# A change to a kernel

A Trainium2 kernel in raw Bass. Each change is traced through the code before it is run; then its result is given, and at the end why.

## The inputs

From the reference program:

~~~python
D_MODEL = 1024
BATCH = 1
SEQ = 512
DEPTH = 2
N_MIXERS = 2
ROPE_THETA = 10000.0
EPS = 1e-6
Q_BLOCK = 128
NEG_INF = -1e30
MAX_POS_OFFSET = 1024
DA_HEAD_DIM = 64
DA_HEADS = D_MODEL // (2 * DA_HEAD_DIM)
MLA_HEADS = 16
MLA_NOPE = 64
MLA_ROPE = 32
MLA_V = 64
MLA_Q_RANK = 384
MLA_KV_RANK = 256
N_GROUPS = 4
EXPERTS_PER_GROUP = 8
TOP_K = 2
EXPERT_FF = 256
kernel_name = "hybrid_diffattn_mla_hmoe_adaln"
~~~

The reference program's inputs, by name, type and shape:

~~~text
x: float32 [1, 512, 1024]
c: float32 [1, 1024]
positions: int32 [1, 512]
ada_w: float32 [2, 1024, 6144]
ada_b: float32 [2, 6144]
norm_mix: float32 [2, 1024]
norm_ffn: float32 [2, 1024]
da_w_qkv: float32 [1, 1024, 3072]
da_q_norm: float32 [1, 64]
da_k_norm: float32 [1, 64]
da_lambda_q1: float32 [1, 64]
da_lambda_k1: float32 [1, 64]
da_lambda_q2: float32 [1, 64]
da_lambda_k2: float32 [1, 64]
da_subln: float32 [1, 128]
da_w_o: float32 [1, 1024, 1024]
mla_w_in: float32 [1, 1024, 672]
mla_q_a_norm: float32 [1, 384]
mla_kv_a_norm: float32 [1, 256]
mla_w_uq: float32 [1, 384, 1536]
mla_w_ukv: float32 [1, 256, 2048]
mla_q_nope_norm: float32 [1, 64]
mla_q_pe_norm: float32 [1, 32]
mla_k_nope_norm: float32 [1, 64]
mla_k_pe_norm: float32 [1, 32]
mla_w_o: float32 [1, 1024, 1024]
moe_w_group: float32 [2, 1024, 4]
moe_b_group: float32 [2, 4]
moe_w_router: float32 [2, 1024, 32]
moe_b_router: float32 [2, 4, 8]
moe_w1: float32 [2, 4, 8, 1024, 256]
moe_w3: float32 [2, 4, 8, 1024, 256]
moe_w2: float32 [2, 4, 8, 256, 1024]
~~~

## The kernel

This version passes the check below. Parts that the changes do not touch are left out, as marked.

~~~python
import math
from contextlib import ExitStack
import concourse.bass as bass
from concourse import mybir
F32 = mybir.dt.float32
BF16 = mybir.dt.bfloat16
I32 = mybir.dt.int32
U32 = mybir.dt.uint32
F16 = mybir.dt.float16
ALU = mybir.AluOpType
ACT = mybir.ActivationFunctionType
AX = mybir.AxisListType
P = 128
D = 1024
S = 512
T = S // P
C = D // P
# ... lines 18 to 28 left out
G, EPG, E, FF = 4, 8, 32, 256
CAP = 64
PAIRS = E // 2
OVER = 2 * CAP
LEVELS = -(-(S - CAP) // OVER)
TAILS = 2 * S // CAP
NPAIR = PAIRS + TAILS
LAST = PAIRS - 1
BETWEEN = 9
# ... lines 38 to 45 left out
RING = 6
BANKS = 3
ADA_SLOTS = (4, 5, 12, 13)
FIRST_SLOTS = (4, 5, 12, 13, 14, 15, 0, 1)
NH = 512
TRI_STEP = S - P
TRI = (T - 1) * TRI_STEP + S
V_SHIFT, V_SCALE, V_GATE = 0, 1, 2
# ... lines 54 to 60 left out
        self.eng, self.sem, self.n = eng, sem, 0
    def link(self, instruction):
        self.n += 1
        instruction.then_inc(self.sem, 1)
        self.eng.wait_ge(self.sem, self.n)
# ... lines 66 to 83 left out
def wait(eng, sem, value):
    if isinstance(value, int) and value <= 0:
        return
    eng.wait_ge(sem, value)
def ada_after(n):
    before = AHEAD + sum(2 if m % 3 < 2 else 1 for m in range(n))
# ... lines 90 to 115 left out
def build(nc, A, out):
    stack = ExitStack()
    with stack:
# ... lines 119 to 122 left out
        def sem(name):
            if name not in sems:
                sems[name] = enter(nc.semaphore("s_" + name))
            return sems[name]
# ... lines 127 to 135 left out
        RV = sb("RV", [P, 4096])
        RQK = sb("RQK", [P, RING * UNIT])
        PS = sb("PS", [P, 3072])
        GM = sb("GM", [P, D])
        GF = sb("GF", [P, D])
        ident = sb("ident", [P, P])
# ... lines 142 to 180 left out
        MODC = sm(2, 6, C)
        GC = sm(4, C)
# ... lines 183 to 199 left out
        wslot = sm(NPAIR)
# ... lines 201 to 220 left out
        OT = view(RA, 0, C, S)
# ... lines 222 to 241 left out
        xg = [view(RV, 1024 * b, D) for b in range(2)]
        xo = view(GM, 0, D)
        xgT = [view(RV, 2048 + 1024 * b, C, P) for b in range(2)]
        ysb = [view(PS, 1024 * b, D) for b in range(2)]
        sil = view(PS, 2048, FF)
        hid = view(PS, 2048 + FF, 2, P)
        hidT = view(PS, 2048 + 2 * FF, 2, P)
# ... lines 249 to 256 left out
        iota_p, starts, steps1 = scratch(PS, P), scratch(PS, NPAIR), scratch(PS, NPAIR)
# ... lines 258 to 270 left out
        hotn = scratch(PS, 2, 2 * T, NPAIR)
        gate_, s1, rank, spot, slotf, over_rank = (scratch(PS, T), scratch(PS, T), scratch(PS, T, E), scratch(PS, T, E),
                                                   scratch(PS, 2 * T), scratch(PS, T, E))
        cnt, extra, cum, incl, base = scratch(PS, E), scratch(PS, E), scratch(PS, E), scratch(PS, 2, E), scratch(PS, E)
        step1, empty, second, tailf = scratch(PS, 2 * T), scratch(PS, NPAIR), scratch(PS, NPAIR), scratch(PS, 1 + TAILS)
        assert at[0] <= 2048
        hotp = view(GM, 0, 2 * T, P)
        def turned(a, t):
# ... lines 279 to 289 left out
        PP = [enter(nc.psum_tensor(f"PP{n}", [P, 2, NH], F32)) for n in range(4)]
        PB = [PP[n // 2][:, n % 2, :] for n in range(8)]
        streams = ring_plan(A)
        plan, arrival, fills, holder = [], [{}, {}], [0] * (BANKS * RING), [None] * (BANKS * RING)
        first_slot, moe_holder = [], []
        for l in range(2):
            now = []
            for key, src, k, slot, free in streams[l]:
                fills[slot] += 1
                now.append((src, k, slot, holder[slot]))
                arrival[l][key] = (slot, 16 * fills[slot])
                holder[slot] = free
            plan.append(now)
            first_slot.append((slot + 1) % RING)
            moe_holder.append(list(holder))
# ... lines 305 to 310 stand in the diff
        s_w = [sem(f"w{s}") for s in range(BANKS * RING)]
        w1 = [A["moe_w1"][l].rearrange("g e (p c) f -> (g e) p (c f)", c=C) for l in range(2)]
        w3 = [A["moe_w3"][l].rearrange("g e (p c) f -> (g e) p (c f)", c=C) for l in range(2)]
        w2 = [A["moe_w2"][l].rearrange("g e (p c) d -> (g e) p (c d)", c=FF // P) for l in range(2)]
        def stored(l, n):
            turn = first_slot[l] if n % BANKS == RING_BANK else 0
            return lambda k: bank[n % BANKS][:, (turn + k) % RING, :]
        block = enter(nc.Block())
        @block.sync
        def _(sp):
            def load_x(src, t):
                sp.dma_start(X[:, t, :], src[t * P:(t + 1) * P, :]).then_inc(sem(f"xl{t}"), 16)
            def stream(l):
                for n, (src, k, slot, held) in enumerate(plan[l]):
                    if l == 0 and 2 <= n < 2 + T:
                        load_x(A["x"][0], n - 2)
                    if l == 1 and n == 0:
                        sp.wait_ge(sem("xl1"), 32)
                    if l == 1 and n == 3:
                        for t in range(2, T):
                            sp.dma_start(Y[t], y_rows[0][t]).then_inc(sem(f"xl{t}"), 16)
                    if l == 1 and n == 6:
                        sp.wait_ge(sem("xc"), T)
                    if held:
                        sp.wait_ge(sem(held[0]), held[1])
                    cols = src.shape[-1]
                    dst = unit(slot)[:, 0:k * cols].rearrange("p (k n) -> p k n", k=k)
                    sp.dma_start(dst, src).then_inc(s_w[slot], 16)
            def free_scores(l, k):
                sp.wait_ge(sem("sc"), 32 * (l + 1))
            def free_ring(l, k):
                name, value = moe_holder[l][(first_slot[l] + k) % RING]
                sp.wait_ge(sem(name), value)
            def free_projected(l, k):
                if k < 2:
                    sp.wait_ge(*((sem("mla_kv"), 4 * T) if l else (sem("wo"), 2 * T)))
                elif k < 4:
                    sp.wait_ge(sem("lg"), T * (l + 1))
                else:
                    sp.wait_ge(*((sem("omla"), 8) if l else (sem("oe"), 32)))
            def experts(l, n, parts=range(6)):
                dst = stored(l, n)
                for k in parts:
                    w, e = (w1, w3, w2)[k // 2], n + PAIRS * (k % 2)
                    if n < BANKS:
                        (free_scores, free_ring, free_projected)[n](l, k)
# ... lines 357 to 362 stand in the diff
                    sp.wait_ge(sem("sc"), 32 + 8)
                    sp.wait_ge(sem("xw"), 16 * T)
                    for t in range(T):
                        load_x(x_d, t)
                for n in range(BETWEEN):
                    experts(l, n, (4, 5, 0, 1, 2, 3) if n == BANKS - 1 else range(6))
                sp.wait_ge(sem("ctl"), l + 1)
                tails = sp.value_load(CTL[0:1, 0:1], min_val=0, max_val=TAILS)
                def overflow(i, b):
                    j = 2 * i + b
                    e = sp.value_load(CTL[0:1, bass.ds(j + 1, 1)], min_val=0, max_val=E - 1)
                    for m, (w, pair_done, tile_done) in enumerate(((w1, "a", "oab"), (w3, "b", "oab"), (w2, "y", "oy"))):
                        if b or not isinstance(i, int):
                            sp.wait_ge(sem(f"{tile_done}{l}"), j)
                        else:
                            sp.wait_ge(sem(pair_done), PAIRS * l + BETWEEN - 1)
                        sp.dma_start(stored(l, BETWEEN + 1)(2 * m),
                                     w[l][bass.ds(e, 1)].rearrange("a p n -> p (a n)")).then_inc(sem(f"wt{l}"), 16)
                overflow_steps(sp, tails, overflow)
                experts(l, BETWEEN)
                experts(l, BETWEEN + 1, (1, 3, 5))
                with sp.If(0 < tails):
# ... lines 385 to 392 stand in the diff
            sp.wait_ge(sem("out"), 16 * T)
        @block.tensor
        def _(pe):
            mm = nc.tensor.matmul
            def take(l, *key):
                slot, value = arrival[l][key]
                pe.wait_ge(s_w[slot], value)
# ... lines 400 to 406 stand in the diff
                                               ident[:, :])
                last.then_inc(sem("xt"), 1)
            def modulated(k, t):
                pe.wait_ge(sem("hA"), 4 * k + t + 1)
                pe.wait_ge(sem("hD"), 4 * k + t + 1)
            def da_project():
                def turn(n):
# ... lines 414 to 416 left out
                    for h in range(4):
                        last = nc.tensor.transpose(PB[4][:, h * P:(h + 1) * P], YT[:, h * P:(h + 1) * P], ident[:, :])
                    last.then_inc(sem("dat"), 1)
                for hb in range(2):
                    for w in range(3):
                        us = [take(0, "qkv", 3 * hb + w, half) for half in range(2)]
                        for t in range(T):
# ... lines 424 to 427 left out
                            for c in range(C):
                                last = mm(PB[n % 4][:, :], HT[:, c, t * P:(t + 1) * P],
                                          us[c // 4][:, (c % 4) * NH:(c % 4 + 1) * NH], start=c == 0, stop=c == C - 1)
# ... lines 431 to 435 left out
            def keep_busy(bank, n):
                for _ in range(n):
                    mm(PB[bank][:, 0:P], ident[:, :], ident[:, :], start=True, stop=True)
            def scores(l, i, pair):
                g, t = divmod(i, T)
                L = (t + 1) * P
                for a in range(2):
                    o = PB[2 * pair + a]
                    if l == 0:
                        c = slice(DH * a, DH * (a + 1))
                        mm(o[:, 0:L], daq[c, g, t * P:L], dak[c, g, 0:L], start=True, stop=False)
                    else:
                        h = 2 * (g % 2) + a
                        mm(o[:, 0:L], mq[g // 2][0:QK, h, t * P:L], mk[g // 2][0:QK, h, 0:L],
                           start=True, stop=False)
                for a in range(2):
                    last = mm(PB[2 * pair + a][:, t * P:L], identb[:, :], maskb[:, :], start=False, stop=True)
# ... lines 453 to 456 left out
            def da_turn(i):
# ... lines 458 to 460 left out
                for k in range(t + 1):
                    last = nc.tensor.transpose(PB[4 + b][:, k * P:(k + 1) * P], pr[b][:, 0, k * P:(k + 1) * P], ident[:, :])
                last.then_inc(sem("tr"), 1)
            def da_values(i):
# ... lines 465 to 467 left out
                for k in range(t + 1):
                    last = mm(PB[6 + b][:, 0:P], aT[b][:, 0, k * P:(k + 1) * P], V[:, k, g * P:(g + 1) * P],
# ... lines 470 to 501 left out
            def project_out(l):
# ... lines 503 to 506 left out
                    pe.wait_ge(sem("on"), t + 1)
# ... lines 508 to 511 left out
                def product(t):
# ... lines 513 to 516 left out
                    for n in range(2):
                        for k in range(C):
                            last = mm(PB[2 * t + n][:, :], (OT, OTM)[l][:, k, t * P:(t + 1) * P],
                                      us[k // 2][:, (k % 2) * D + n * NH:(k % 2) * D + (n + 1) * NH],
                                      start=k == 0, stop=k == C - 1)
                        last.then_inc(sem("wo"), 1)
                def logits(t):
                    modulated(k1, t)
                    for c in range(C):
                        last = mm(PB[0][:, t * NR:(t + 1) * NR], HT[:, c, t * P:(t + 1) * P], WGR[:, c, :],
                                  start=c == 0, stop=c == C - 1)
# ... lines 528 to 547 left out
            def route(l):
# ... lines 549 to 552 left out
                mm(PB[6][:, 0:T * E], trib[:, :], Mb.rearrange("p t e -> p (t e)"), start=True, stop=False)
                for t in range(T - 1):
                    last = mm(ranks[:, t + 1:], onesb[:, :], Mb[:, t].unsqueeze(1).broadcast_to([P, T - 1 - t, E]),
                              start=False, stop=t == T - 2)
                last.then_inc(sem("rank"), 1)
                for t in range(T):
                    last = mm(PB[7][:, T * E:(T + 1) * E], onesb[:, :], Mb[:, t], start=t == 0, stop=t == T - 1)
                last.then_inc(sem("rank"), 1)
                keep_busy(3, 5)
                for h in range(2):
                    pe.wait_ge(sem("hotp"), 2 * l + h + 1)
                    for j in range(T * h, T * h + T):
                        last = mm(PB[2][:, 0:PAIRS], hot_place[:, j], hot_token[:, j], start=j == 0, stop=j == 2 * T - 1)
# ... lines 566 to 568 left out
            def weigh_places(l):
                pe.wait_ge(sem("hot"), l + 1)
                for j in range(2 * T):
                    last = mm(PB[7][:, 0:2 * NPAIR], hotp[:, j], hotn[:, :, j], start=j == 0, stop=j == 2 * T - 1)
                last.then_inc(sem("tab"), 1)
            def turn_rows(rows, done):
                for c in range(C):
                    last = nc.tensor.transpose(PB[c % 2][:, (c // 2) * P:(c // 2 + 1) * P], rows[:, c * P:(c + 1) * P], ident[:, :])
                last.then_inc(done, 1)
            def turn_pair(l, n):
                b, m = n % 2, PAIRS * l + n
                pe.wait_ge(sem(f"gath{b}"), 16 * (PAIRS // 2 * l + n // 2 + 1))
# ... lines 581 to 588 stand in the diff
                return last
            def turn_hidden(done):
                for c in range(2):
                    last = nc.tensor.transpose(PB[4][:, c * P:(c + 1) * P], hid[:, c, :], ident[:, :])
                last.then_inc(done, 1)
            def out_of_hidden(w, tiles):
                for m in range(2):
                    for c in range(2):
                        for s0, s1, e in tiles:
# ... lines 598 to 603 stand in the diff
                def arrived(k):
                    for e in range(2):
# ... lines 606 to 615 stand in the diff
                if n == 0:
                    weigh_places(l)
                if n < LAST:
                    turn_pair(l, n + 1)
# ... lines 620 to 625 stand in the diff
                out_of_hidden(w, tiles).then_inc(sem("y"), 1)
            def overflow_tile(l, i, b):
                j, tiles = 2 * i + b, ((0, OVER, 0),)
                w = stored(l, BETWEEN + 1)
                if not b and isinstance(i, int):
                    pe.wait_ge(sem("xA"), PAIRS * l + BETWEEN + 1)
                    pe.wait_ge(sem("xD"), PAIRS * l + BETWEEN + 1)
                    pe.wait_ge(sem("yD"), PAIRS * l + BETWEEN)
# ... lines 634 to 637 left out
                into_hidden(PB[2], 0, w, 0, tiles)
                into_hidden(PB[3], 0, w, 1, tiles).then_inc(sem(f"oab{l}"), 1)
# ... lines 640 to 642 left out
                out_of_hidden(w, tiles).then_inc(sem(f"oy{l}"), 1)
                pe.wait_ge(sem(f"oyD{l}"), j + 1)
            def mix(hot, b, t, banks):
                for m in range(2):
                    last = mm(PB[banks[m]][:, :], hot[:, t * P:(t + 1) * P], ysb[b][:, m * NH:(m + 1) * NH],
                              start=True, stop=True)
                return last
            def mix_last(l, t):
                pe.wait_ge(sem("yD"), PAIRS * (l + 1))
                wait(pe, sem("xc"), T * l + t - 1 if t >= 2 else 0)
# ... lines 653 to 659 stand in the diff
                tails = pe.value_load(CTL[0:1, 0:1], min_val=0, max_val=TAILS)
                def overflow(i, b):
                    overflow_tile(l, i, b)
                overflow_steps(pe, tails, overflow)
                for n in range(BETWEEN, PAIRS):
                    expert_step(l, n)
                for t in range(T if l else 0):
                    mix_last(1, t)
            def turn_latents(t):
# ... lines 669 to 673 left out
                for k in range(QRC + KVC):
                    o = PB[4][:, k * P:(k + 1) * P] if k < QRC else PB[5][:, (k - QRC) * P:(k - QRC + 1) * P]
                    last = nc.tensor.transpose(o, LT_[:, k * P:(k + 1) * P], ident[:, :])
                last.then_inc(sem("ltt"), 1)
            def latents():
                W = QR + KVR + ROPE
                def project(t, between=lambda: None):
                    wait(pe, sem("lev"), t - 1)
                    modulated(2, t)
                    for m, (c0, c1) in enumerate(((0, QR), (QR, W))):
                        for c in range(C):
                            last = mm(PB[2 * (t % 2) + m][:, 0:c1 - c0], HT[:, c, t * P:(t + 1) * P],
                                      us[c // 3][:, (c % 3) * W + c0:(c % 3) * W + c1], start=c == 0, stop=c == C - 1)
# ... lines 687 to 707 left out
            def mla():
                uq = [take(1, "uq", k) for k in range(QRC)]
                ukv = [take(1, "ukv", k) for k in range(KVC)]
                def project(n):
# ... lines 712 to 718 left out
                    for k in range(QRC):
                        last = mm(PB[2 * pair][:, 0:4 * QK], CT[:, k, t * P:(t + 1) * P],
# ... lines 721 to 786 left out
        def _(act):
# ... lines 788 to 795 left out
            def squares(k, t):
# ... lines 797 to 800 left out
                else:
                    act.wait_ge(sem("res"), 4 * (k // 2) + t + 1)
# ... lines 803 to 805 left out
                fn(view(PS, 0, D), X[:, t, :], ACT.Square, accum_out=ss[:, t:t + 1]).then_inc(sem("sq"), 1)
                act.wait_ge(sem("sq"), 4 * k + t + 1)
                fn(sd[:, t:t + 1], ss[:, t:t + 1], ACT.Sqrt, bias=eps, scale=1.0 / D).then_inc(sem("sd"), 1)
            def modulate(k, t):
# ... lines 810 to 812 left out
                for c in range(C // 2):
                    last = fn(HT[:, c, t * P:(t + 1) * P], PB[2 * t][:, c * P:(c + 1) * P], ACT.Identity,
                              bias=MODC[:, l, 3 * w + V_SHIFT, c:c + 1], scale=GC[:, k, c:c + 1])
# ... lines 816 to 822 left out
            def root(out_, in_, scale, s):
                fn(out_, in_, ACT.Sqrt, bias=eps, scale=scale).then_inc(sem(s), 1)
            def da_project():
                def turned(m):
# ... lines 827 to 830 left out
                    if w == 0:
                        fn(daq[:, 4 * hb:4 * hb + 4, t * P:(t + 1) * P], src, ACT.Identity).then_inc(sem("datev"), 1)
                    else:
                        fn(dak[:, 4 * hb:4 * hb + 4, t * P:(t + 1) * P], src, ACT.Identity).then_inc(sem("datev"), 1)
                for hb in range(2):
                    for w in range(3):
                        for t in range(T):
# ... lines 838 to 840 left out
                            if w == 2:
                                act.wait_ge(sem("daev"), n)
                                fn(V[:, t, hb * NH:(hb + 1) * NH], PB[n % 4][:, :], ACT.Identity).then_inc(sem("daev"), 1)
# ... lines 844 to 851 left out
            def exps(l, i, pair):
                t, b, n = i % T, i % 2, 32 * l + i
                L = (t + 1) * P
                dst = prm[i % 4] if l else pr[b]
# ... lines 856 to 862 left out
            def da_turned(i):
# ... lines 864 to 866 left out
                fn(aT[b][:, 0, 0:L], PB[4 + b][:, 0:L], ACT.Identity).then_inc(sem("datA"), 1)
            def mla_turned(i):
# ... lines 869 to 871 left out
                if mla_on_vector(i):
                    fn(turned(0, t), PB[4][:, 0:(t + 1) * P].rearrange("p (k q) -> p k q", k=t + 1),
                       ACT.Identity).then_inc(sem("tev"), 1)
                else:
                    fn(turned_pair(t), PP[2][:, :, 0:(t + 1) * P].rearrange("p a (k q) -> p a k q", k=t + 1),
                       ACT.Identity).then_inc(sem("tev"), 1)
            def da_attention():
                def output(i):
                    (g, t), b = divmod(i, T), i % 2
                    act.wait_ge(sem("av"), i + 1)
                    fn(OTOK[:, t, g * P:(g + 1) * P], PB[6 + b][:, 0:P], ACT.Identity,
                       scale=inv[:, i % 4, 0:1]).then_inc(sem("oe"), 1)
# ... lines 884 to 893 left out
            def output_norm(t):
# ... lines 895 to 898 left out
                fn(view(PS, 0, D), OTOK[:, t, :], ACT.Square).then_inc(sem("osq"), 1)
                act.wait_ge(sem("oss"), t + 1)
                root(hsd[:, 0, 8 * t:8 * t + 8], hss[:, 0, 8 * t:8 * t + 8], 1.0 / P, "osd")
            def output_turn(t):
                act.wait_ge(sem("ott"), t + 1)
                for half in range(2):
                    dst = OT[:, 4 * half:4 * half + 4, t * P:(t + 1) * P]
# ... lines 906 to 908 left out
            def latent_sums(t):
# ... lines 910 to 918 left out
                fn(sd[:, 6:7], ss[:, 6:7], ACT.Sqrt, bias=eps, scale=1.0 / ROPE).then_inc(sem("lsd"), 1)
# ... lines 920 to 936 left out
            def turn_latents(t):
                act.wait_ge(sem("ltt"), t + 1)
                for k in range(QRC):
                    last = fn(CT[:, k, t * P:(t + 1) * P], PB[4][:, k * P:(k + 1) * P], ACT.Identity, scale=qan[:, k:k + 1])
                last.then_inc(sem("ltevA"), 1)
            def mla():
                def project(n):
# ... lines 944 to 953 left out
                    fn(V[:, t, hb * 256:(hb + 1) * 256].rearrange("p (h x) -> p h x", h=4), kv[:, :, NOPE:],
                       ACT.Identity).then_inc(sem("msq"), 1)
                    act.wait_ge(sem("mss"), n + 1)
                    fn(hsd[:, b, 0:8], hss[:, b, 0:8], ACT.Ln, bias=eps, scale=1.0 / NOPE)
                    fn(hsd[:, b, 8:12], hss[:, b, 8:12], ACT.Ln, bias=eps, scale=1.0 / ROPE).then_inc(sem("msd"), 1)
                    act.wait_ge(sem("msd"), n + 1)
                    wait(act, sem("my"), n - 1)
                    fn(hrs[:, b, 0:12], hsd[:, b, 0:12], ACT.Exp, scale=-0.5).then_inc(sem("mrs"), 1)
                def queries_out(n):
# ... lines 963 to 966 left out
                    fn(mq[hb][0:QK, :, t * P:(t + 1) * P], PB[4][0:QK, :].rearrange("p (h q) -> p h q", h=4),
                       ACT.Identity, scale=qnc[0:QK, :]).then_inc(sem("mtev"), 1)
                def output(g):
                    act.wait_ge(sem("av"), 32 + 4 * g + 4)
                    fn(OTM[:, g, :], PB[6 + g % 2][:, :], ACT.Identity).then_inc(sem("omla"), 1)
# ... lines 972 to 994 left out
            def modulate_rows(l, b, done):
                for c in range(0, C, 2):
                    last = fn(xgT[b][:, c, :], PB[0][:, (c // 2) * P:(c // 2 + 1) * P], ACT.Identity,
                              bias=MODC[:, l, 3 + V_SHIFT, c:c + 1], scale=GC[:, 2 * l + 1, c:c + 1])
                last.then_inc(done, 1)
            def modulate_pair(l, n):
                m = PAIRS * l + n
# ... lines 1002 to 1007 stand in the diff
                fn(hidT, PB[4][:, 0:2 * P].rearrange("p (a q) -> p a q", a=2), ACT.Identity).then_inc(done, 1)
            def expert_step(l, n):
                m = PAIRS * l + n
                act.wait_ge(sem("a"), m + 1)
                wait(act, sem("hid"), m)
                gated(sem("sil"))
                act.wait_ge(sem("ht"), m + 1)
                wait(act, sem("y"), m)
                hidden_out(sem("hT"))
            def overflow_tile(l, i, b):
                j = 2 * i + b
                act.wait_ge(sem(f"oturn{l}"), 2 * j + 1)
                if not b and isinstance(i, int):
                    act.wait_ge(sem("b"), PAIRS * l + BETWEEN)
# ... lines 1022 to 1026 left out
            def load_rows(l):
                act.wait_ge(sem("rows"), l + 1)
                for b in range(2):
                    act.wait_ge(sem(f"scat{b}"), 16 * SCATS[b] * (l + 1))
# ... lines 1031 to 1037 stand in the diff
                act.wait_ge(sem("ctl"), l + 1)
                tails = act.value_load(CTL[0:1, 0:1], min_val=0, max_val=TAILS)
                def overflow(i, b):
                    overflow_tile(l, i, b)
                overflow_steps(act, tails, overflow)
                fn(sd[:, 7:8], eps, ACT.Silu)
                for n in range(BETWEEN, PAIRS):
                    expert_step(l, n)
                    if n < LAST:
                        modulate_pair(l, n + 1)
                load_rows(l)
# ... lines 1049 to 1057 left out
            fn(view(SCR, 2304, T, 48), view(SCR, 1280, T, 48), ACT.Sin, scale=0.5).then_inc(sem("sin"), 1)
# ... lines 1059 to 1070 left out
            experts(0)
# ... lines 1072 to 1076 left out
            experts(1)
        @block.vector
        def _(dve):
# ... lines 1080 to 1082 left out
            tt, ts, stt, red = v.tensor_tensor, v.tensor_scalar, v.scalar_tensor_tensor, v.tensor_reduce
# ... lines 1084 to 1089 left out
            def ada(u):
                slot, value = arrival[0][("ada", u)]
                n, q = divmod(u, 4)
                l, w = divmod(n, 6)
                dve.wait_ge(s_w[slot], value)
                for c in range(2):
                    wt = unit(slot)[:, c * D:(c + 1) * D]
                    last = stt(wt, wt, 1.0, condb, ALU.mult, ALU.mult, accum_out=MODC[:, l, w, 2 * q + c:2 * q + c + 1])
                last.then_inc(sem("ada"), 1)
                if q == 3:
# ... lines 1100 to 1102 left out
                    tt(MODC[:, l, w], MODC[:, l, w], ADB[:, l, w], ALU.add).then_inc(sem("mod"), 1)
            def gains(k):
                l, w = divmod(k, 2)
                dve.wait_ge(sem("mod"), 6 * l + 3 * w + V_SCALE + 1)
                stt(GC[:, k], MODC[:, l, 3 * w + V_SCALE], 1.0, NRM[:, w, l], ALU.add, ALU.mult).then_inc(sem("gc"), 1)
# ... lines 1108 to 1164 left out
            def da_attention():
# ... lines 1166 to 1174 left out
                def turned(i):
# ... lines 1176 to 1181 left out
                for i in range(32):
# ... lines 1183 to 1185 left out
                    if not da_on_scalar(i):
                        turned(i)
            def output_norm():
                for t in range(T):
                    o = slice(8 * t, 8 * t + 8)
# ... lines 1191 to 1195 left out
                    tt(ot, ot, over(hrs[:, 0, o], 2, P), ALU.mult).then_inc(sem("on"), 1)
            def residual(l, t):
                if l:
                    dve.wait_ge(sem(f"xl{t}"), 48)
                for n in range(2):
                    m = 8 * l + 2 * t + n
# ... lines 1202 to 1209 stand in the diff
            def add_sums(t):
                dve.wait_ge(sem("ysum"), t)
                return tt(X[:, t], X[:, t], Y[t][:, 0], ALU.add)
            def add_mixed(t, banks):
                for m in range(2):
                    cols = slice(m * NH, (m + 1) * NH)
                    last = tt(X[:, t, cols], X[:, t, cols], PB[banks[m]][:, :], ALU.add)
# ... lines 1217 to 1222 left out
            def spread(hot, token):
                ts(hot, token_row, token, None, ALU.is_equal)
# ... lines 1225 to 1231 left out
            def gate(l):
# ... lines 1233 to 1265 left out
                link(ts(half_of, half_of, float(CAP), None, ALU.mult))
# ... lines 1267 to 1269 left out
                ts(over_cap, raw, CAP - 0.5, 1024.0, ALU.is_ge, ALU.mult)
                link(tt(place, raw, half_of, ALU.add))
                link(tt(place, place, over_cap, ALU.add))
                for h in range(2):
                    js = slice(T * h, T * h + T)
# ... lines 1275 to 1279 left out
                ts(second[:, 0:PAIRS], PB[2][:, 0:PAIRS], S + 0.5, -float(S), ALU.is_le, ALU.mult)
                link(ts(empty[:, 0:PAIRS], PB[2][:, 0:PAIRS], -1.0, 2.0 * S, ALU.mult, ALU.add))
# ... lines 1282 to 1292 left out
                link(ts(base, cum, float(OVER), float(E * CAP - CAP), ALU.mult, ALU.add))
                link(tt(base, base, first, ALU.subtract))
                link(ts(over_rank, rank, float(CAP), None, ALU.is_ge))
# ... lines 1296 to 1300 left out
            def weigh(l):
# ... lines 1302 to 1308 left out
                link(tt(s1, Wt[:, :, 0], Wt[:, :, 1], ALU.add))
                link(v.reciprocal(s1, s1))
                link(tt(gate_, top4, gate_, ALU.subtract))
                link(stt(s1, s1, 2.0, gate_, ALU.mult, ALU.mult))
                link(tt(Wt, Wt, over(s1, 2, 2), ALU.mult))
                link(tt(slots, over(slotf, 2, NPAIR), over(starts, 1, 2 * T), ALU.is_ge))
                link(red(step1, slots, AX.X, ALU.add))
                link(stt(slotf, step1, -float(P), slotf, ALU.mult, ALU.add))
                link(ts(slotf, slotf, float(P), None, ALU.add))
                link(tt(hotn[:, 1], over(step1, 2, NPAIR), over(steps1, 1, 2 * T), ALU.is_equal))
                tt(hotn[:, 0], hotn[:, 1], over(token1.rearrange("p t k -> p (t k)"), 2, NPAIR), ALU.mult)
                link(tt(hotn[:, 1], hotn[:, 1], over(Wt.rearrange("p t k -> p (t k)"), 2, NPAIR), ALU.mult))
# ... lines 1321 to 1327 stand in the diff
                tt(idx[:, PAIRS:], empty[:, PAIRS:], second[:, PAIRS:], ALU.add)
                tt(tokf, empty, second, ALU.add)
                v.tensor_copy(row[:, :], empty).then_inc(sem("idx"), 1)
            def control(l):
                cur = incl[:, 0]
                o16 = view(GM, 0, TAILS, E)
                o16b = view(GM, TAILS * E, TAILS, E)
# ... lines 1335 to 1341 left out
            def modulate_rows(l, b, done):
                for c in range(1, C, 2):
                    last = ts(xgT[b][:, c, :], PB[1][:, (c // 2) * P:(c // 2 + 1) * P], GC[:, 2 * l + 1, c:c + 1],
                              MODC[:, l, 3 + V_SHIFT, c:c + 1], ALU.mult, ALU.add)
                last.then_inc(done, 1)
            def modulate_pair(l, n):
                m = PAIRS * l + n
# ... lines 1349 to 1354 stand in the diff
            def rows_out(b, weight, done):
                for m in range(2):
                    cols = slice(m * NH, (m + 1) * NH)
                    last = stt(ysb[b][:, cols], PB[5 + m][:, :], weight, GF[:, cols], ALU.mult, ALU.mult)
                last.then_inc(done, 1)
            def expert_step(l, n):
                m = PAIRS * l + n
                dve.wait_ge(sem("b"), m + 1)
                dve.wait_ge(sem("sil"), m + 1)
                wait(dve, sem("ht"), m)
# ... lines 1365 to 1371 stand in the diff
                    dve.wait_ge(sem("iota"), 2 * l + 2)
                    spread(hot_last, tokf[:, n:n + 1])
                dve.wait_ge(sem("y"), m + 1)
                wait(dve, sem(f"scat{n % 2}"), 16 * (SCATS[n % 2] * l + n // 2))
                if n == BETWEEN + 1:
                    dve.wait_ge(sem("rows"), l + 1)
                rows_out(n % 2, wslot[:, n:n + 1], sem("yD"))
                if n == 0:
                    control(l)
            def overflow_tile(l, i, b):
                j = 2 * i + b
                v.tensor_copy(wci[:, 0:1], wslot[:, bass.ds(PAIRS + j, 1)])
                dve.wait_ge(sem(f"oturn{l}"), 2 * j + 1)
                if not b and isinstance(i, int):
                    dve.wait_ge(sem("b"), PAIRS * l + BETWEEN)
# ... lines 1387 to 1392 left out
                    dve.wait_ge(sem(f"osc{l}"), 16 * j)
                else:
                    dve.wait_ge(sem("scat0"), 16 * (SCATS[0] * l + BETWEEN // 2 + 1))
                rows_out(0, wci[:, 0:1], sem(f"oyD{l}"))
# ... lines 1397 to 1404 stand in the diff
                dve.wait_ge(sem("ctl"), l + 1)
                tails = dve.value_load(CTL[0:1, 0:1], min_val=0, max_val=TAILS)
                def overflow(i, b):
                    overflow_tile(l, i, b)
                overflow_steps(dve, tails, overflow)
                for n in range(BETWEEN, PAIRS):
                    expert_step(l, n)
                if l:
                    dve.wait_ge(sem("xl0"), 64)
                    link(tt(X[:, 0], X[:, 0], Y[0][:, 0], ALU.add))
                    link(tt(X[:, 0], X[:, 0], Y[0][:, 1], ALU.add))
                    dve.wait_ge(sem("mix"), T + 1)
                    add_mixed(0, (2, 3)).then_inc(sem("xc"), 1)
                    dve.wait_ge(sem("xc"), T + 1)
                    v.memset(wci[:, 1:2], 0.0).then_inc(sem("res"), 1)
                    for t in range(1, T):
                        add_last(1, t)
                        add_sums(t).then_inc(sem("res"), 1)
            def latent_rows(t):
# ... lines 1424 to 1428 left out
                ts(LT_[:, 0:QR], o[0][:, 0:QR], rs[:, 4:5], None, ALU.mult)
                ts(LT_[:, QR:], o[1][:, 0:KVR], rs[:, 5:6], None, ALU.mult).then_inc(sem("ln"), 1)
# ... lines 1431 to 1455 left out
            def rotate2(dst, src, cos, sin, t):
# ... lines 1457 to 1463 left out
                link(ts(dst, m1[:, 0], rs[:, 6:7], None, ALU.mult))
# ... lines 1465 to 1469 left out
            def mla():
# ... lines 1471 to 1512 left out
                def probabilities_out(i):
                    g, t = divmod(i, T)
                    if mla_on_vector(i):
                        dve.wait_ge(sem("tr"), 32 + i + 1)
                        wait(dve, sem("av"), 32 + i - T + 1 if g else 0)
                        v.tensor_copy(turned(1, t), PB[5][:, 0:(t + 1) * P].rearrange("p (k q) -> p k q", k=t + 1)).then_inc(
# ... lines 1519 to 1535 left out
            def tables():
# ... lines 1537 to 1543 left out
                link(ts(kk, ang, 1.0 / TWO_PI, None, ALU.mult))
                link(ts(kk, kk, MAGIC, None, ALU.add))
                link(ts(kk, kk, MAGIC, None, ALU.subtract))
                for part in (PI_A, PI_B, PI_C):
                    link(stt(ang, kk, -part, ang, ALU.mult, ALU.add))
                ts(ang, ang, math.pi * (1 - 1e-7), -math.pi * (1 - 1e-7), ALU.min, ALU.max).then_inc(sem("tables"), 1)
                dve.wait_ge(sem("sin"), 1)
                link(tt(lam[:, 2:3], lam[:, 1:2], lam[:, 0:1], ALU.subtract))
                link(ts(lam[:, 3:4], lam[:, 2:3], -LAMBDA_INIT, None, ALU.add))
                ts(qnc, qnc, QK ** -0.5, None, ALU.mult)
                ts(bgrs[:, :, E:], bgrs[:, :, E:], 0.5, None, ALU.mult)
                link(ts(subc, subc, 1.0 - LAMBDA_INIT, None, ALU.mult))
# ... lines 1556 to 1558 left out
                link(ts(cs, cs, -2.0, 1.0, ALU.mult, ALU.add))
                link(ts(gnb[:, 0:DH], gnb[:, 0:DH], DH ** -0.5, None, ALU.mult))
                for tab, half_dim, at, g0 in ((DT, DH // 2, 0, 0), (RT, ROPE // 2, DH // 2, 2 * DH)):
                    n = half_dim
                    for w in range(2):
# ... lines 1564 to 1570 left out
                        link(ts(tab[:, :, 2 * w + 1, 0:n], tab[:, :, 2 * w + 1, 0:n], -1.0, None, ALU.mult))
# ... lines 1572 to 1577 left out
            for t in range(T):
                modulate(0, t)
            tables()
            da_project()
# ... lines 1582 to 1588 stand in the diff
            gains(2)
# ... lines 1590 to 1596 stand in the diff
        @block.gpsimd
        def _(pool):
            g = nc.gpsimd
            g.memset(onesb[:, :], 1.0)
            g.memset(ident[:, :], 0.0)
# ... lines 1602 to 1604 left out
            g.affine_select(out=ident[:, :], in_=ident[:, :], compare_op=ALU.not_equal, fill=1.0, base=0,
# ... lines 1606 to 1611 left out
            g.tensor_copy(identb[:, :], ident[:, :]).then_inc(sem("const"), 1)
# ... lines 1613 to 1616 left out
            g.iota(i16f, [[1, TAILS]], base=0, channel_multiplier=0, allow_small_or_imprecise_dtypes=True)
            g.iota(first, [[CAP, 2], [P, PAIRS]], base=0, channel_multiplier=0, allow_small_or_imprecise_dtypes=True)
            g.iota(th, [[OVER, LEVELS]], base=CAP, channel_multiplier=0, allow_small_or_imprecise_dtypes=True).then_inc(sem("pool"), 1)
            pool.wait_ge(sem("pool"), 2)
# ... lines 1621 to 1627 stand in the diff
                pool.dma_start(mod_d[2 * l + w].rearrange("(p c) -> p c", c=C), MODC[:, l, 3 * w + V_GATE]).then_inc(sem("mo"), 16)
                pool.wait_ge(sem("mo"), 16 * (2 * l + w + 1))
            last_token = pool.to_reg(S - 1)
# ... lines 1631 to 1637 left out
            g.memset(GF[:, :], 0.0).then_inc(sem("pool"), 1)
            def settle():
                pool.sem_inc(sem("pool_turns"), 1)
            def layer(l):
# ... lines 1642 to 1644 left out
                g.iota(starts, [[P, NPAIR]], base=0, channel_multiplier=0, allow_small_or_imprecise_dtypes=True)
                g.iota(steps1, [[1, NPAIR]], base=1, channel_multiplier=0, allow_small_or_imprecise_dtypes=True)
# ... lines 1647 to 1649 left out
                if l == 0:
                    pool.wait_ge(sem("pool"), 3)
                    for m in range(2):
                        pool.dma_start(y_d[m].rearrange("(a p) n -> p a n", p=P),
                                       GF[:, :].unsqueeze(1).broadcast_to([P, 2 * T, D])).then_inc(sem("mo"), 16)
# ... lines 1655 to 1659 left out
                pool.wait_ge(sem("res"), T * (l + 1))
                def gather(dst, at, done):
                    settle()
                    pool.indirect_dma_start(dst, None, xn_d[l][:, :], bass.IndirectOffsetOnAxis(ap=at, axis=0),
                                            bounds_check=last_token, oob_is_err=False).then_inc(done, 16)
                def gather_pair(n):
                    if n < PAIRS:
                        b, q = n % 2, PAIRS // 2 * l + n // 2
                        wait(pool, sem("xgt"), PAIRS * l + n - 1 if n >= 2 else 0)
                        wait(pool, sem(f"gath{b}"), 16 * q)
                        gather(xg[b], idx[:, n:n + 1], sem(f"gath{b}"))
                def scatter(b, at, done):
                    settle()
                    pool.indirect_dma_start(y_d[l][:, :], bass.IndirectOffsetOnAxis(ap=at, axis=0), ysb[b], None,
                                            bounds_check=last_row, oob_is_err=False).then_inc(done, 16)
                def scatter_pair(n):
                    b, q = n % 2, n // 2
                    wait(pool, sem(f"scat{1 - b}"), 16 * (SCATS[1 - b] * l + q + b))
                    pool.wait_ge(sem("yD"), PAIRS * l + n + 1)
# ... lines 1679 to 1711 left out
                pool.wait_ge(sem("scat0"), 16 * (SCATS[0] * l + BETWEEN // 2 + 1))
# ... lines 1713 to 1731 left out
def kernel(**inputs):
# ... lines 1733 to 1737 left out
    def cols(a, lead):
# ... lines 1739 to 1749 left out
    bias = [np.concatenate([np.ravel(inputs["moe_b_router"][l])] + 2 * [np.ravel(inputs["moe_b_group"][l])]) for l in range(2)]
# ... lines 1751 to 1760 left out
    for name, a in laid.items():
        arrays["in_" + name] = a
        A[name] = nc.dram_tensor("in_" + name, a.shape, mybir.dt.from_np(a.dtype), kind="ExternalInput").ap()
# ... lines 1764 to 1767 left out
~~~

## The check

Each version is built for the chip and then run in the instruction-level simulator with its race detector on. The run must end, and the outputs must be finite and agree with the reference within bounds. A version can fail by a data race, a semaphore race, a deadlock, NaN or inf, wrong values, a read of memory that it has not written, or a refusal by the build. The simulator fills memory that was never written with NaN and refuses most reads of bytes that still belong to an earlier tile. The race detector takes semaphore waits and drains, with what follows from them, as order. Queue order serves between TensorE's matmuls and transposes, except in the row-tile case below; on another engine it does not order a compute instruction's write after an earlier compute instruction's read, whatever the distance. It also counts as data races, when nothing orders them, two engines on one PSUM bank and 32-partition quadrant, reads included; two matmuls from different row tiles of one tiling mode into one bank and quadrant; and two Pool instructions in which different Q7 cores both read or both write the same 16 partitions, the cores being counted from each operand's start partition. A wait on an engine's compute instruction covers its earlier compute instructions. Most reads of SBUF or PSUM bytes last written under another tensor's name are refused, padding included.

## Change 1, to the kernel above

~~~diff
--- before.py
+++ after.py
@@ -305,6 +305,9 @@
             for n in range(PAIRS):
                 for k in range(6):
                     slot = (RING, 0, 2 * RING)[n % BANKS] + (k if n % BANKS != RING_BANK else (first_slot[l] + k) % RING)
+                    if n == LAST and k >= 4:
+                        fills[slot] += 1
+                        arrival[l][("part", k)] = (slot, 16 * fills[slot])
                     fills[slot] += 1
                     arrival[l][("moe", n, k)] = (slot, 16 * fills[slot])
             holder = [("y", PAIRS - 2)] * RING + [None] * (2 * RING)
@@ -357,6 +360,15 @@
                     else:
                         sp.wait_ge(sem("aby"[k // 2]), PAIRS * l + n - BANKS + 1)
                     sp.dma_start(dst(k), w[l][e]).then_inc(s_w[arrival[l][("moe", n, k)][0]], 16)
+            def last_experts(l):
+                experts(l, LAST, range(4))
+                dst = stored(l, LAST)
+                for c in range(2):
+                    for k in (4, 5):
+                        sp.wait_ge(sem("y"), PAIRS * l + LAST - BANKS + 1)
+                        cols = slice(c * D, (c + 1) * D)
+                        sp.dma_start(dst(k)[:, cols], w2[l][LAST + PAIRS * (k - 4)][:, cols]).then_inc(
+                            s_w[arrival[l][("part", k)][0]], 16)
             for l in range(2):
                 stream(l)
                 if l:
@@ -385,8 +397,9 @@
                     sp.wait_ge(sem(f"oy{l}"), tails)
                     sp.sem_inc(sem("sp_turns"), 1)
                 experts(l, BETWEEN + 1, (0, 2, 4))
-                for n in range(BETWEEN + 2, PAIRS):
+                for n in range(BETWEEN + 2, LAST):
                     experts(l, n)
+                last_experts(l)
             for t in range(T):
                 sp.wait_ge(sem("res"), 2 * T + t + 1)
                 sp.dma_start(out[t * P:(t + 1) * P, :], X[:, t, :]).then_inc(sem("out"), 16)
@@ -400,7 +413,7 @@
                 return unit(slot)
             def transpose_x(k, t):
                 if k in (1, 3):
-                    pe.wait_ge(sem("oev"), 8 * (k // 2) + 2 * t + 2)
+                    pe.wait_ge(sem("res"), 4 * (k // 2) + t + 1)
                 pe.wait_ge(sem("xn"), 4 * k + t + 1)
                 for c in range(C):
                     last = nc.tensor.transpose(PB[2 * t + c // 4][:, c % 4 * P:(c % 4 + 1) * P], XN[:, t, c * P:(c + 1) * P],
@@ -581,8 +594,18 @@
                 wait(pe, sem("xA"), m)
                 wait(pe, sem("xD"), m)
                 turn_rows(xg[b], sem("xgt"))
-            def into_hidden(o, b, w, m, tiles):
+            def turn_first_pair(l):
+                pe.wait_ge(sem("gath0"), 16 * (PAIRS // 2 * l + 1))
+                wait(pe, sem("xA"), PAIRS * l)
+                wait(pe, sem("xD"), PAIRS * l)
                 for c in range(C):
+                    last = nc.tensor.transpose(PB[4 * (c // 4) + c % 2][:, (c // 2 % 2) * P:(c // 2 % 2 + 1) * P],
+                                               xg[0][:, c * P:(c + 1) * P], ident[:, :])
+                    if c == C // 2 - 1:
+                        last.then_inc(sem("xh"), 1)
+                last.then_inc(sem("xgt"), 1)
+            def into_hidden(o, b, w, m, tiles, chunks=range(C)):
+                for c in chunks:
                     for s0, s1, e in tiles:
                         last = mm(o[s0:s1, 0:FF], xgT[b][:, c, s0:s1], w(2 * m + e)[:, c * FF:(c + 1) * FF],
                                   start=c == 0, stop=c == C - 1)
@@ -598,6 +621,16 @@
                             last = mm(PB[5 + m][s0:s1, :], hidT[:, c, s0:s1],
                                       w(4 + e)[:, c * D + m * NH:c * D + (m + 1) * NH], start=c == 0, stop=c == 1)
                 return last
+            def last_out_of_hidden(l, w, tiles):
+                for c in range(2):
+                    for k in (4, 5):
+                        slot, value = arrival[l][("moe", LAST, k) if c else ("part", k)]
+                        pe.wait_ge(s_w[slot], value)
+                    for m in range(2):
+                        for s0, s1, e in tiles:
+                            last = mm(PB[5 + m][s0:s1, :], hidT[:, c, s0:s1],
+                                      w(4 + e)[:, c * D + m * NH:c * D + (m + 1) * NH], start=c == 0, stop=c == 1)
+                return last
             def expert_step(l, n):
                 tiles = ((0, CAP, 0), (CAP, 2 * CAP, 1))
                 b, m, w = n % 2, PAIRS * l + n, stored(l, n)
@@ -606,10 +639,14 @@
                         slot, value = arrival[l][("moe", n, 2 * k + e)]
                         pe.wait_ge(s_w[slot], value)
                 arrived(0)
+                wait(pe, sem("sil"), m)
+                if n == 0:
+                    pe.wait_ge(sem("xhA"), l + 1)
+                    pe.wait_ge(sem("xhD"), l + 1)
+                    into_hidden(PB[2], b, w, 0, tiles, range(C // 2))
                 pe.wait_ge(sem("xA"), m + 1)
                 pe.wait_ge(sem("xD"), m + 1)
-                wait(pe, sem("sil"), m)
-                into_hidden(PB[2], b, w, 0, tiles).then_inc(sem("a"), 1)
+                into_hidden(PB[2], b, w, 0, tiles, range(0 if n else C // 2, C)).then_inc(sem("a"), 1)
                 arrived(1)
                 wait(pe, sem("hid"), m)
                 into_hidden(PB[3], b, w, 1, tiles).then_inc(sem("b"), 1)
@@ -620,6 +657,11 @@
                 pe.wait_ge(sem("hid"), m + 1)
                 wait(pe, sem("hT"), m)
                 turn_hidden(sem("ht"))
+                if n == LAST:
+                    pe.wait_ge(sem("hT"), m + 1)
+                    wait(pe, sem("yD"), m)
+                    last_out_of_hidden(l, w, tiles).then_inc(sem("y"), 1)
+                    return
                 arrived(2)
                 pe.wait_ge(sem("hT"), m + 1)
                 wait(pe, sem("yD"), m)
@@ -653,7 +695,7 @@
                 banks = ((4, 7) if t % 2 else (2, 3)) if l else (4 + 2 * (t % 2), 5 + 2 * (t % 2))
                 mix(hot_last, LAST % 2, t, banks).then_inc(sem("mix"), 1)
             def experts(l):
-                turn_pair(l, 0)
+                turn_first_pair(l)
                 for n in range(BETWEEN):
                     expert_step(l, n)
                 pe.wait_ge(sem("ctl"), l + 1)
@@ -1002,6 +1044,15 @@
                 act.wait_ge(sem("xgt"), m + 1)
                 wait(act, sem("b"), m - 1)
                 modulate_rows(l, n % 2, sem("xA"))
+            def modulate_first_pair(l):
+                for h, (turned, done) in enumerate((("xh", "xhA"), ("xgt", "xA"))):
+                    act.wait_ge(sem(turned), PAIRS * l + 1 if h else l + 1)
+                    if l and not h:
+                        act.wait_ge(sem("b"), PAIRS - 1)
+                    for c in (4 * h, 4 * h + 2):
+                        last = fn(xgT[0][:, c, :], PB[4 * h][:, (c // 2 % 2) * P:(c // 2 % 2 + 1) * P], ACT.Identity,
+                                  bias=MODC[:, l, 3 + V_SHIFT, c:c + 1], scale=GC[:, 2 * l + 1, c:c + 1])
+                    last.then_inc(sem(done), 1)
             def gated(done):
                 fn(sil, PB[2][:, 0:FF], ACT.Silu).then_inc(done, 1)
             def hidden_out(done):
@@ -1031,7 +1082,7 @@
                 for t in range(T if l else 2):
                     act.dma_start(Y[t], y_rows[l][t]).then_inc(sem(f"xl{t}"), 16)
             def experts(l):
-                modulate_pair(l, 0)
+                modulate_first_pair(l)
                 for n in range(BETWEEN):
                     expert_step(l, n)
                     modulate_pair(l, n + 1)
@@ -1202,8 +1253,7 @@
                     dve.wait_ge(sem("wo"), m + 1)
                     tmp = view(PS, 1024 + NH * n, NH)
                     cols = slice(n * NH, (n + 1) * NH)
-                    tt(tmp, PB[2 * t + n][:, :], GM[:, cols], ALU.mult).then_inc(sem("oev"), 1)
-                    dve.wait_ge(sem("oev"), m + 1)
+                    link(tt(tmp, PB[2 * t + n][:, :], GM[:, cols], ALU.mult))
                     last = tt(X[:, t, cols], X[:, t, cols], tmp, ALU.add)
                 last.then_inc(sem("res"), 1)
                 dve.wait_ge(sem("res"), 4 * l + t + 1)
@@ -1321,7 +1371,7 @@
                 tt(hotp, over(slotf, 2, P), over(iota_p, 1, 2 * T), ALU.is_equal).then_inc(sem("hot"), 1)
             def tables_out(l):
                 dve.wait_ge(sem("tab"), 2 * l + 2)
-                v.tensor_copy(wslot, PB[7][:, NPAIR:2 * NPAIR]).then_inc(sem("wslot"), 1)
+                link(v.tensor_copy(wslot, PB[7][:, NPAIR:2 * NPAIR]))
                 ts(second, PB[7][:, 0:NPAIR], S + 0.5, -float(S), ALU.is_ge, ALU.mult)
                 link(ts(empty, PB[7][:, 0:NPAIR], 0.0, float(NOWHERE), ALU.is_equal, ALU.mult))
                 link(stt(empty, PB[7][:, 0:NPAIR], -1.0, empty, ALU.add, ALU.add))
@@ -1349,6 +1399,15 @@
                 dve.wait_ge(sem("xgt"), m + 1)
                 wait(dve, sem("b"), m - 1)
                 modulate_rows(l, n % 2, sem("xD"))
+            def modulate_first_pair(l):
+                for h, (turned, done) in enumerate((("xh", "xhD"), ("xgt", "xD"))):
+                    dve.wait_ge(sem(turned), PAIRS * l + 1 if h else l + 1)
+                    if l and not h:
+                        dve.wait_ge(sem("b"), PAIRS - 1)
+                    for c in (4 * h + 1, 4 * h + 3):
+                        last = ts(xgT[0][:, c, :], PB[4 * h + 1][:, (c // 2 % 2) * P:(c // 2 % 2 + 1) * P],
+                                  GC[:, 2 * l + 1, c:c + 1], MODC[:, l, 3 + V_SHIFT, c:c + 1], ALU.mult, ALU.add)
+                    last.then_inc(sem(done), 1)
             def hidden(done):
                 tt(hid, sil.rearrange("p (m c) -> p c m", c=2), PB[3][:, 0:FF].rearrange("p (m c) -> p c m", c=2),
                    ALU.mult).then_inc(done, 1)
@@ -1365,7 +1424,6 @@
                 hidden(sem("hid"))
                 if n == 0:
                     tables_out(l)
-                    dve.wait_ge(sem("wslot"), l + 1)
                 if n < LAST:
                     modulate_pair(l, n + 1)
                 else:
@@ -1397,8 +1455,8 @@
                 dve.wait_ge(sem(f"oyD{l}"), j + 1)
                 v.memset(wci[:, 1:2], 0.0)
             def experts(l):
-                dve.wait_ge(sem(f"gf{l}"), 16)
-                modulate_pair(l, 0)
+                dve.wait_ge(sem("gf"), 16 * (l + 1))
+                modulate_first_pair(l)
                 weigh(l)
                 for n in range(BETWEEN):
                     expert_step(l, n)
@@ -1582,7 +1640,7 @@
             gains(1)
             da_attention()
             output_norm()
-            dve.wait_ge(sem("gm0"), 16)
+            dve.wait_ge(sem("gm"), 16)
             norm(1, residual)
             gate(0)
             experts(0)
@@ -1590,7 +1648,7 @@
             latents()
             mla()
             gains(3)
-            dve.wait_ge(sem("gm1"), 16)
+            dve.wait_ge(sem("gm"), 32)
             norm(3, residual)
             gate(1)
             experts(1)
@@ -1621,7 +1679,7 @@
             def router_weights(l):
                 pool.dma_start(WGR[:, :, :], A["router"][l]).then_inc(sem("wgr"), 16)
             def gate_row(l, w):
-                dst, s = ((GM, f"gm{l}"), (GF, f"gf{l}"))[w]
+                dst, s = ((GM, "gm"), (GF, "gf"))[w]
                 pool.dma_start(dst[:, :], mod_d[2 * l + w].partition_broadcast(P)).then_inc(sem(s), 16)
             def gate_out(l, w):
                 pool.wait_ge(sem("mod"), 6 * l + 3 * w + V_GATE + 1)
~~~

### Trace

1. Hunks in the diff's order.
- Fill table: for expert 15, k = 4 and 5, an extra fill per slot, under key `("part", k)`.
- `last_experts`: the w2 tile of expert 15 is loaded as two column halves, both on `s_w[slot]`.
- Issue loop: `range(BETWEEN + 2, LAST)`, then `last_experts(l)`.
- `transpose_x`: waits on `res`, not `oev`.
- `turn_first_pair`: transposes into PB[0], PB[1], PB[4], PB[5]; increments `xh`, `xgt`. `into_hidden` gains `chunks`.
- `last_out_of_hidden`: c outermost, with a wait for each half; PB[5], PB[6].
- `expert_step` on PE: pair 0 is split at c = 4; the last pair takes the new path.
- ACT and DVE `modulate_first_pair`: `xhA`, `xhD`, xgT[0].
- `residual` and `tables_out`: `oev` and `wslot` become `link`.
- `gm0`/`gm1` and `gf0`/`gf1` become `gm` and `gf`.

2. Fill numbers. LAST = 15 and 15 % 3 = 0, so the slots are RING + k: 10 for k = 4 and 11 for k = 5. Bank 0 holds experts 0, 3, 6, 9, 12, 15. Slot 10 had one fill each, so with no other fills in layer 0 the part value is 16·6 = 96 and the final value 16·7 = 112. Any fills from `ring_plan` move both equally. In layer 1 the table counts on from the seventh fill. SP issues exactly two DMAs per slot, so the totals agree with the table and later waits do not run short.

3. Bytes of the split load. `cols` is 0:1024, then 1024:2048. `w2` is laid out `p (c d)`, so half c is chunk c, and the products read `c * D + m * NH`. The halves match the reads. Is the bank free? The wait is `y` >= 16l + 13, which is met after expert 12, the previous holder of bank 0. Overwriting is ordered.

4. Order of the two loads as seen by their semaphore. For k = 4 the instructions on SP are: wait y, DMA half 0 with `.then_inc(s_w[10], 16)`, wait y (k = 5), DMA half 0 on s_w[11], wait y, DMA half 1 with the same s_w[10], and likewise s_w[11]. All four y waits have one value, so after the first they hold nothing back. Nothing between the two DMAs on s_w[10] waits for s_w[10] or for PE's use of half 0. Both are in flight together.

5. What does PE wait for? `arrival[l][("part", k)]` gives 96 on slot 10, and the matmuls for c = 0 then read columns 0:1024. The count before the pair is 80. It can climb to 96 with, say, 12 increments of half 0 and 4 of half 1. The Trainium skill's DMA page says each of up to 16 engines posts its own +1, that completion is not FIFO per issuing engine, and that two in-flight DMAs sharing a semaphore let the earlier threshold pass before the earlier data has landed. Could the common SP queue close this? The same page says the completion semaphore is the ordering available and the queue is no substitute. The wait for 112 is sound, being the full total; the wait for 96 can be met by different increments. This is not closed.

6. Did an earlier fill of slot 10 have the same shape? Expert 12's fill reaches 80 and PE waits for it in `arrived(2)` before `y` = 13, which SP awaits before the next DMA. That chain orders wait before increment. Only the new pair lacks it.

7. First pair on PE. c = 0..3 go to PB[0], PB[1] (columns 0 and 128), c = 4..7 to PB[4], PB[5]. After `xh`, ACT reads PB[0] and DVE PB[1] while PE writes PB[4] and PB[5]: banks differ. For the second half ACT reads PB[4] with c = 4, 6 at columns 0, 128 (c // 2 % 2 = 0, 1), and DVE reads PB[5] with c = 5, 7. Indices agree. PE's `turn_hidden` into PB[4] comes after `xA`/`xD` >= m + 1. `turn_pair(l, 1)` writes PB[0], PB[1] after xA >= 16l + 1, whose instruction follows the `xhA` ones. The earlier readers of PB[4], PB[5] in `modulate` are awaited by `modulated(k1, t)` before the logits.

8. xgT[0] in layer 1: last read by expert 14 of layer 0, whose `b` is the 15th. The new wait is `b` >= PAIRS − 1 = 15. In layer 0 there is no earlier expert. The count `xh` is one per layer, awaited as l + 1. At h = 1 the wait is `xgt` >= 16l + 1. These counts are right.

9. `into_hidden` split: chunks 0..3 start at c = 0; chunks 4..7 stop at c = 7; both after `wait(pe, sem("sil"), m)`. For n > 0, `range(0 if n else 4, C)` is all eight. Each tile is 64 partitions, thus separate quadrants, so the start of one does not clear the other's bits. DVE's PB[2] reads in `gate` feed idx, and the gather follows it, so the write is behind those reads.

10. `last_out_of_hidden`: with c outermost, PB[5] and PB[6] each get start at c = 0 and stop at c = 1, on separate quadrants per tile. hidT is awaited through hT >= m + 1, and the banks through yD >= m. The sums are right once the data is there.

11. `residual`: `res` is 4l + t + 1, and `transpose_x` waits for 4·(k // 2) + t + 1: k = 1 gives 1..4, k = 3 gives 5..8. The res instruction follows both PB reads on DVE, so it covers them. `link` fences each product before its add. `wslot` gets a fence right after the copy. Whether left-out lines wait on `oev` or `wslot` cannot be seen.

12. `gm` goes 16, 32 and `gf` 16, 32. The DVE waits match one DMA per layer. The call sites of `gate_row` are left out, so the order of the second increment behind the first wait is not shown; GM and GF are in use by layer 0 until late, which makes that order a need of the data too.

13. Weighing. The pair-0 pipeline, the banks and the counts hold. What stands is step 5: the wait for the first half on slots 10 and 11 is on a semaphore that two unordered DMAs raise, with nothing to tell their increments apart. It exists on every schedule as an ambiguity of the semaphore, in layer 0 already. The stale read behind it would be a data race, but the wait itself is the first thing to be faulted. The forecast is a semaphore race at PE's wait on `("part", 4)` in layer 0.

Verdict before the run: it fails with a semaphore race (chance of passing: 10 in 100).

### Result

The version failed with a semaphore race.

~~~text
SemaphoreRace: PE (I-3316) waits for semaphore $110 s_w10 >= 96, which can be met by SP (I-498) (incremented it to 96) and also by SP (I-502) (incremented it to 112): on hardware the wait may pass after either.
~~~

## Trying a fix

Step 5 of the trace found this fault. On `s_w10`, I-498 (to 96) is SP's first-half load and I-502 (to 112) the second, while PE's I-3316 wants 96 for `("part", 4)`; slot 11 has the same slip. The first halves need a semaphore that no second half raises.

~~~diff
--- before.py
+++ after.py
@@ -306,7 +306,4 @@
                 for k in range(6):
                     slot = (RING, 0, 2 * RING)[n % BANKS] + (k if n % BANKS != RING_BANK else (first_slot[l] + k) % RING)
-                    if n == LAST and k >= 4:
-                        fills[slot] += 1
-                        arrival[l][("part", k)] = (slot, 16 * fills[slot])
                     fills[slot] += 1
                     arrival[l][("moe", n, k)] = (slot, 16 * fills[slot])
@@ -369,5 +366,5 @@
                         cols = slice(c * D, (c + 1) * D)
                         sp.dma_start(dst(k)[:, cols], w2[l][LAST + PAIRS * (k - 4)][:, cols]).then_inc(
-                            s_w[arrival[l][("part", k)][0]], 16)
+                            s_w[arrival[l][("moe", LAST, k)][0]] if c else sem("w2h"), 16)
             for l in range(2):
                 stream(l)
@@ -624,6 +621,8 @@
             def last_out_of_hidden(l, w, tiles):
                 for c in range(2):
-                    for k in (4, 5):
-                        slot, value = arrival[l][("moe", LAST, k) if c else ("part", k)]
+                    if c == 0:
+                        pe.wait_ge(sem("w2h"), 32 * (l + 1))
+                    for k in (4, 5) if c else ():
+                        slot, value = arrival[l][("moe", LAST, k)]
                         pe.wait_ge(s_w[slot], value)
                     for m in range(2):
~~~

`w2h` gets 32 per layer, all from the two first halves, and PE wants all 32; layer 1's increments follow SP's wait for `y` >= 29, hence PE's layer 0 wait. `s_w10` and `s_w11` return to one fill per expert, and the table drops the extra. One name is added, where the change freed four and added three, so the semaphore total should fit. The remaining risk is a hidden fault in the first-pair split or in the unseen `gate_row` calls. Chance of passing: 85 in 100.

The patched version passed the check.

The run confirms that the split load passes with `w2h`; the patched version was not run on a chip. This cures the fault: PE asks for all 32 increments of the two first halves in each layer, and `s_w10` and `s_w11` each count one load of the last pair. Nothing is given up, since PE already waited for both first halves before its c = 0 products. The first-pair split and the merged `gm` and `gf` passed only as part of the whole.

## Why change 1 failed

The rule comes from how a DMA completes: its semaphore counts up to 16 engines that finish independently, so a partial total says nothing about one DMA while another in flight raises the same semaphore. Before the change each slot got one whole load of the last pair, PE awaited its full value before `y`, and SP's next load into that slot came behind a wait.

A chip is harmed too: the c = 0 matmuls could read pair 12's old w2 weights (not run).

The trace in hindsight. Steps 4 and 5 decided it, and both hold: SP waits for nothing that would part the two loads on a slot, and the first threshold can be reached by a mix of their increments.

Step 1 is false at "The w2 tile of expert 15 is loaded as two column halves": `w2[l][LAST + PAIRS * (k - 4)]` takes two tiles, experts 15 and 31. The finding does not depend on it.

Step 11's doubt over left-out waits on `oev` or `wslot`, and step 12's over the second `gm` and `gf` increments, rested on unprinted lines. The patched version keeps those edits, so the check accepts them; the chip is not settled by that. Step 9's ordering of the PB[2] reads also leaned on parts of `gate` and the gather that are left out.

To carry over. When one DMA load is split into parts that are awaited separately, check that no wait asks for a partial total of a semaphore while another DMA on it, issued without being held behind that total or that wait, may be in flight. Give each separately awaited part its own semaphore, or hold the next DMA on that semaphore until the earlier DMA's full count has arrived or the wait for that count has passed; either order is enough.
